# A change to a kernel

A Trainium2 kernel in raw Bass. Each change is traced through the code before it is run; then its result is given, and at the end why.

## The inputs

From the reference program:

~~~python
D_MODEL = 1024
BATCH = 1
SEQ = 256
DEPTH = 2
HEAD_DIM = 64
ATTN_SCALE = HEAD_DIM ** -0.5
ROPE_THETA = 10000.0
Q_BLOCK = 128
NEG_INF = -1e30
NORM_EPS = 1e-6
A_HEADS = D_MODEL // (4 * HEAD_DIM)
A_KV_HEADS = max(1, A_HEADS // 2)
A_WINDOW = 128
B_HEADS = D_MODEL // (4 * HEAD_DIM)
B_KV_HEADS = 1
CMP_STRIDE = 16
CMP_LEN = 2 * CMP_STRIDE
CMP_HIDDEN = 4 * HEAD_DIM
SLC_LEN = 64
SLC_TOPK = 16
NSA_WINDOW = 512
SLC_FORCED_SCORE = 1e9
C_HEAD_DIM = 128
C_HEADS = D_MODEL // (2 * C_HEAD_DIM)
CONV_WIDTH = 4
GDN_CHUNK = 64
D_FF_RAW = -(-8 * D_MODEL // 3)
D_FF = -(-D_FF_RAW // 256) * 256
A_Q = A_HEADS * HEAD_DIM
A_KV = A_KV_HEADS * HEAD_DIM
B_Q = B_HEADS * HEAD_DIM
B_KV = B_KV_HEADS * HEAD_DIM
B_GATES = 3 * B_HEADS
C_QK = C_HEADS * C_HEAD_DIM
MIX_WIDTH = A_Q + B_Q + C_QK
IN_SPLITS = (A_Q, A_KV, A_KV, B_Q, B_KV, B_KV, B_KV, B_KV, B_KV, B_KV, B_GATES, 3 * C_QK, C_QK, C_HEADS, C_HEADS)
IN_WIDTH = sum(IN_SPLITS)
N_HEADS = 16
A_HEADS_2 = 8
def setup_inputs(seed=0):
    out = dict(first_inputs(seed))
    for name, value in second_inputs(seed + 1).items():
        if name != "x":
            out[name + "_2"] = value
    return out
def setup_inputs(seed=0):
    import zlib
    import numpy as np
    out = dict(_drawn_inputs(seed))
    spreads = {}
    factors = {'attn_sinks': 5.828,
     'cmp_pe_k': 8.0,
     'cmp_pe_v': 3.861,
     'idx_k_norm_2': 3.211,
     'ffn_norm_2': 2.752,
     'conv_b_2': 2.769,
     'final_norm_2': 2.835}
    for name, (base, spread) in spreads.items():
        noise = np.random.default_rng([zlib.crc32(name.encode()), seed]).standard_normal(out[name].shape)
        drawn = base * np.exp(spread * noise) if base else spread * noise
        out[name] = jnp.asarray(drawn.astype(out[name].dtype))
    for name, factor in factors.items():
        out[name] = (out[name] * factor).astype(out[name].dtype)
    return out
~~~

## The kernel

This version passes the check below. Parts that the changes do not touch are left out, as marked.

~~~python
import concourse.bass as bass
from concourse import mybir
from contextlib import ExitStack
F32 = mybir.dt.float32
F32R = mybir.dt.float32r
ALU = mybir.AluOpType
ACT = mybir.ActivationFunctionType
AX = mybir.AxisListType
P = 128
S = 256
QT = S // P
D = 1024
KT = D // P
# ... lines 14 to 18 left out
CH = 512
HALF = KT * CH // 2
AHEAD = 3
ADA_L = 6 * D // CH
ADA = L1 * ADA_L
ADA_FIRST = 2 * D // CH
SLOTS = 3
# ... lines 26 to 42 left out
V1 = dict(norm_mix=(0, 8), norm_ffn=(8, 8), ada_b=(16, 48), conv=(64, 48), gnorm=(112, 128), sink=(240, 4),
# ... lines 44 to 54 left out
        self.eng, self.sem, self.n = eng, sem, 0
# ... lines 56 to 63 left out
def hybrid_then_mixture(nc, xT, c, vec1, vec2, consts, dist, table, ada, w_mix, w_tok, w_cmp, w_out, w_gu, w_dn,
# ... lines 65 to 70 left out
    ada_at = []
    KINDS = dict(columns=((2, 4), (1, 2, 3, 4)), tokens=((1, 3), (2, 3)), rows=((1, 3), (2, 3)),
                 down=((1, 2), (2,)), tail=((1, 4), (2, 3, 4)), compress=((), ()))
    def phase(name, kinds, size=HALF, ada_after=()):
        ph = phases[name] = dict(n0=count["chunk"], e0=count["event"], t0=count["tile"], u0=len(halves), chunks=len(kinds),
                                 at=[], kinds=kinds, tile_event=[])
        for j, kind in enumerate(kinds):
            ends, tiles = KINDS[kind]
            e, n = count["event"], count["chunk"]
            ph["at"].append(n)
            halves.extend((n, part, size, e + end) for part, end in enumerate(ends))
            ph["tile_event"].extend(e + t for t in tiles)
            count["event"] += ends[-1] if ends else 1
            chunk_end.append(("event", count["event"]))
            count["chunk"] += 1
            if j in ada_after:
                ada_chunks(1)
        count["tile"] = ph["t0"] + len(ph["tile_event"])
        ph["u1"] = len(halves)
    def ada_chunks(n):
        for _ in range(n):
            if late_ada(len(ada_at)):
                ada_at.extend([None] * (2 + ADA_FIRST))
            ada_at.append(count["chunk"])
            chunk_end.append(("sums", len(ada_at)))
            count["chunk"] += 1
    def late_ada(m):
        return ADA_L - 2 <= m < ADA_L + ADA_FIRST or m >= ADA - 2
    NEXT_ADA = (1, 3, 5, 7)
# ... lines 100 to 110 stand in the diff
    phase("even", ["columns", "columns", "tokens"] * 2 + ["columns"] * 2)
    phase("tail", ["tail"], KT * TAILW // 2)
    phase("o0", OUT)
    phase("up0", UP)
    phase("down0", DOWN, FT * P // 2)
    phase("odd", ["columns", "tokens"] + ["columns"] * 3 + ["tokens"])
    phase("o1", OUT)
    phase("up1", UP)
    phase("down1", DOWN, FT * P // 2)
# ... lines 120 to 127 stand in the diff
    late = [u for l in range(L1) for u in range(phases[f"out{l}"]["u0"], phases[f"out{l}"]["u0"] + AHEAD)]
    norm_input = [None, "out0", "dn0", "out1", "dn1", None, "o0", "down0", "o1", "down1"]
    in_place = 4
    split_norms = [n for n in range(len(norm_input) - 1) if n != in_place]
    norm_end = [KT * (n + 1 - (n >= in_place)) for n in range(len(norm_input))]
    ctx = ExitStack()
    with ctx:
        def sb(name, shape):
            return ctx.enter_context(nc.sbuf_tensor(name, shape, F32))
        def sem(name):
            return ctx.enter_context(nc.semaphore(name))
        first_byte = (nc.sbuf_base + 31) // 32 * 32
        ring = sb("ring", [P, SLOTS, KT * CH])
# ... lines 141 to 144 left out
        sizes = dict(ring=4 * SLOTS * KT * CH, h=4 * KT * S, mix=4 * KT * S, lg=4 * DEPTH * NG * S)
# ... lines 146 to 151 left out
        c_wide = sb("c_wide", [P, KT, 32])
# ... lines 153 to 174 left out
        w_lo = split_part("w_lo", "ring", 0, SLOTS, KT * CH)
# ... lines 176 to 193 left out
        conv = view(3108, 12, S)
# ... lines 195 to 229 left out
        acc = view(18432, 2, CH)
# ... lines 231 to 240 left out
        bank = ctx.enter_context(nc.psum_tensor("bank", [P, 8, 512], F32))
# ... lines 242 to 253 left out
            return ap.rearrange("p (a m) -> p a m", a=1).to_broadcast([ap.shape[0], n, ap.shape[1]])
        def along(ap, n):
            return ap.rearrange("p (m a) -> p m a", a=1).to_broadcast([ap.shape[0], ap.shape[1], n])
        first_in = sem("first_in")
        consts_in = sem("consts_in")
        tables_in = sem("tables_in")
        vec2_in = sem("vec2_in")
        c_loaded = sem("c_loaded")
        slot_in = [sem(f"slot_in{s}") for s in range(SLOTS)]
        gemm_ready = sem("gemm_ready")
        gemm_freed = sem("gemm_freed")
        c_ready = sem("c_ready")
# ... lines 266 to 272 stand in the diff
        sq_ready = sem("sq_ready")
        ssq_ready = sem("ssq_ready")
        std_ready = sem("std_ready")
        hn_ready = sem("hn_ready")
        h_hi_ready = sem("h_hi_ready")
        w_hi_ready = sem("w_hi_ready")
        w_lo_ready = sem("w_lo_ready")
        mix_hi_ready = sem("mix_hi_ready")
        mix_ready = sem("mix_ready")
        act_hi_ready = sem("act_hi_ready")
        hidden_ready = sem("hidden_ready")
        h_ready = sem("h_ready")
# ... lines 285 to 358 left out
        LO, HI = slice(0, HD), slice(HD, P)
        def hybrid_units(l):
            us = []
            for qt in range(QT):
                qs, w = slice(qt * P, qt * P + P), P * (qt + 1)
                rows = [(0, LO), (1, LO), (0, HI), (1, HI)]
                us.append(dict(
                    q=[rot[r, t, qs] for t, r in rows], k=[rot[r, 2, 0:w] for _, r in rows], w=w,
# ... lines 367 to 373 left out
            for qt in range(QT):
                qs, w = slice(qt * P, qt * P + P), P * (qt + 1)
# ... lines 376 to 394 left out
        def biased_units(q0, k0, v0, groups, bset, g0, sel, step=2):
            us = []
            for g in range(groups):
                for qt in range(QT):
                    qs, w = slice(qt * P, qt * P + P), P * (qt + 1)
                    rows = [(0, LO), (1, LO), (0, HI), (1, HI)]
                    head = [0, 2, 1, 3]
                    us.append(dict(
                        q=[qk2[r, q0 + step * g + t, qs] for t, r in rows],
                        k=[qk2[r, k0 + step * g + t, 0:w] for t, r in rows], w=w,
# ... lines 405 to 423 left out
        def _(sp):
            sp.dma_start(c_in[:, :], c).then_inc(c_loaded, 16)
            def load(n, src, size):
                if n >= SLOTS:
                    kind, value = chunk_end[n - SLOTS]
                    sp.wait_ge(gemm_ready if kind == "event" else acc_ready, value)
                sp.dma_start(ring[:, n % SLOTS, 0:size], src).then_inc(slot_in[n % SLOTS], 16)
            def load_phase(name, src, per_chunk, size):
# ... lines 432 to 436 left out
                if turns > 1:
                    with sp.Fori(0, turns) as i:
                        for j in range(SLOTS):
                            sp.wait_ge(gemm_ready, i * (SLOTS * per_chunk) + e0 + per_chunk * (j + 1))
                            sp.dma_start(ring[:, (n0 + j) % SLOTS, 0:size].rearrange("p (a n) -> p a n", a=1),
# ... lines 442 to 449 left out
            def load_ada(m):
                load(ada_at[m], ada[m], full)
            for l in range(L1):
                if l == 0:
                    for dst, src in ((dist_sb[:, :, :], dist), (table_sb[:, :], table)):
                        sp.dma_start(dst, src).then_inc(tables_in, 16)
                    load_ada(0)
                    load_ada(1)
                    for dst, src in ((x[:, :, :], xT), (cn[:, 0:CN_FIRST], consts[:, 0:CN_FIRST]),
                                     (v1[:, :, 0:V1_FIRST], vec1[:, :, 0:V1_FIRST])):
                        sp.dma_start(dst, src).then_inc(first_in, 16)
                    for m in range(2, ADA_FIRST):
                        load_ada(m)
                m = ADA_L * l + ADA_FIRST
                for j, at in enumerate(phases[f"conv{l}"]["at"]):
                    load(at, w_mix[l][j], full)
                    if l == j == 0:
# ... lines 467 to 481 stand in the diff
                    sp.dma_start(bias_wide, bass.AP(tensor=bias_dram.tensor, offset=0,
                                                    ap=[[BIAS_W, 32], [0, P], [1, BIAS_W]])).then_inc(wide_out, 16)
                load_phase(f"out{l}", w_out[l], 0, full)
                load_phase(f"gu{l}", w_gu[l], 4, full)
                load_phase(f"dn{l}", w_dn[l], 2, FT * P)
            for j in range(SLOTS):
                load(phases["even"]["n0"] + j, even_in[j], full)
            sp.wait_ge(wide_out, 16)
            sp.wait_ge(gemm_freed, phases["even"]["t0"])
            for a in range(2):
                skewed = bass.AP(tensor=bias_wide.tensor, offset=a * 16 * P * BIAS_W + P - 1,
                                 ap=[[BIAS_W - 1, P], [P * BIAS_W, 16], [1, S]])
# ... lines 494 to 508 left out
        def _(pe):
            def chunk_in(n):
                pe.wait_ge(slot_in[n % SLOTS], 16 * (n // SLOTS + 1))
# ... lines 512 to 546 left out
            def first_tiles(w, src, ready):
                (wh, wl), (xh, xl) = w, src
                for k in range(KT):
                    ready(k)
                    for m in range(2):
                        cs = slice(m * P, m * P + P)
# ... lines 553 to 556 left out
            def token_tile(out, w, lo, hi, src, qt, k0=0, ks=KT):
                (wh, wl), (xh, xl) = w, src
                qs = slice(qt * P, qt * P + P)
# ... lines 560 to 581 left out
                    for qt in range(QT):
                        if part == 0:
                            tile_free(name, j + qt)
                        last = token_tile(bank[:, (first_bank + j + qt) % 4, CH // 2 * part:CH // 2 * (part + 1)], w, 0, CH // 2,
                                          (hi_T, h_lo), qt)
                        if part == 1 or qt == QT - 1:
                            last.then_inc(gemm_ready, 1)
            def norm_sums(n):
                for k in range(KT):
                    if k % 2 == 0:
                        pe.wait_ge(sq_ready, 4 * n + k // 2 + 1)
                    last = nc.tensor.matmul(bank[:, 7, 0:S], const("ones"), h[:, k, :],
                                            start=(k == 0), stop=(k == KT - 1))
# ... lines 595 to 618 stand in the diff
                    for t in range(4):
                        at = MOD_COL + 4 * m + t
                        if ada_at[m] is not None:
                            sums_m, ones = acc[:, m % 2, :], const("pick")[:, 0:1]
                        else:
                            sums_m, ones = late_sums[:, m % 2, :], const("ones")[:, 0:1]
                        last = nc.tensor.matmul(bank[:, 7, at:at + 1], sums_m[:, t * P:t * P + P], ones,
                                                start=True, stop=True)
                    last.then_inc(mod_ready, 1)
            def scores(u):
                U = units[u]
                if U["woven"]:
                    pe.wait_ge(logits_done, u)
# ... lines 632 to 640 left out
                    last = nc.tensor.matmul(bank[:, U["bank"] + s // 2, (s % 2) * S:(s % 2) * S + U["w"]],
                                            U["q"][s], U["k"][s], start=True, stop=True)
# ... lines 643 to 654 left out
            def values(u):
# ... lines 656 to 660 left out
                for heads in U["pv"]:
                    for kt, n in tiles:
                        for lo, hi, rows, col, v in heads:
                            last = nc.tensor.matmul(
                                bank[rows, 6, col * P:(col + hi - lo) * P], v(kt), pT[0:n, u % 2, kt, lo * P:hi * P],
# ... lines 666 to 685 left out
            def token_major(l, part):
                pe.wait_ge(silu_ready, 3 * l + part + 1)
                for cc in range(2):
                    group(l, 2 * part + cc, [conv[:, 4 * part + hd, cc * P:cc * P + P] for hd in range(GH)])
# ... lines 690 to 695 left out
                else:
                    pe.wait_ge(g_arg, 3 * l + 3)
                nc.tensor.matmul(bank[:, 4 + t % 2, 0:S], const("rot"), raw[:, t, :], start=True, stop=True)\
                    .then_inc(rot_ready, 1)
            def log_decays(l):
                pe.wait_ge(g_ready, l + 1)
                pe.wait_ge(rope_done, 7 * l + 4)
                nc.tensor.matmul(bank[:, 7, 0:NCH], upper, small[:, 96:96 + NCH], start=True, stop=True)
                for ch in range(NCH):
                    last = nc.tensor.matmul(bank[:, 4 + ch // 4, (ch % 4) * P:(ch % 4) * P + P], gB[:, ch, :], upper,
                                            start=True, stop=True)
                last.then_inc(gc_ready, 1)
            def input_columns(l, ready):
# ... lines 709 to 721 stand in the diff
                    u = phases[f"tok{l}"]["u0"] + part
                    half_in(u)
                    for qt in range(QT):
                        last = token_tile(bank[:, qt, 0:TOKW], split_half(u, TOKW), 0, TOKW, src, qt,
                                          KT // 2 * part, KT // 2)
                        if part == 1 or qt == QT - 1:
# ... lines 728 to 753 stand in the diff
                    w = ring[:, nn % SLOTS, :].rearrange("p (k n) -> p k n", k=CMP_PAIRS)
                    for k in range(CMP_PAIRS):
                        rows = slice(32 * (k % 4), 32 * (k % 4) + 32)
                        last = nc.tensor.matmul(bank[rows, 6, S * kv:S * kv + S], xpe[:, kv, k, :], w[:, k, :],
                                                start=k < 4, stop=k >= CMP_PAIRS - 4, tile_position=(0, 32 * (k % 4)))
                    last.then_inc(gemm_ready, 1)
                pe.wait_ge(rope_done, 7 * (l + 1))
                scores(u0)
                pe.wait_ge(gemm_freed, phases[f"out{l}"]["t0"])
                pe.wait_ge(scaled, l + 1)
                lists = [[kb[:, 4 * cc + i, :] for i in range(4)] for cc in range(2)] \
                    + [[kn[:, 4 * cc + i, :] for i in range(4)] for cc in range(2)] \
                    + [[qn[:, 4 * cc + i, :] for i in range(4)] for cc in range(2)] + [[qd[:, i, :] for i in range(4)]]
# ... lines 767 to 785 left out
                for ht in range(2):
                    last = nc.tensor.matmul(bank[0:N_CMP, 6, 64:64 + HD], hid[:, 1, ht, :], w2v[:, ht, :],
                                            start=(ht == 0), stop=(ht == 1))
                last.then_inc(kc_ps_ready, 1)
                for lv in range(LEVELS):
                    here, there = (0, 2) if lv % 2 == 0 else (2, 0)
                    pe.wait_ge(mb_ready, l * LEVELS + lv + 1)
                    for half in range(2):
                        if lv:
                            pe.wait_ge(x_upd, l * 2 * LEVELS + 2 * (lv - 1) + half + 1)
                        for i in range(4):
                            ch = 4 * half + i
# ... lines 798 to 807 stand in the diff
                        if half:
                            there = here
                        for i in range(4):
                            ch = 4 * half + i
                            if lv < LEVELS - 1:
                                nc.tensor.matmul(bank[:, there, i * P:i * P + P], XT[:, ch, :], T1[:, ch, :],
                                                 start=True, stop=True)
                            last = nc.tensor.matmul(bank[:, there + 1, i * P:i * P + P], T1[:, ch, :], XT[:, ch, :],
                                                    start=True, stop=True)
                        last.then_inc(dx_ready, 1)
# ... lines 818 to 825 stand in the diff
                for ch in range(NCH):
                    nc.tensor.matmul(bank[:, ch // 4, (ch % 4) * P:(ch % 4) * P + P], XT[:, ch, :], vb[:, ch, :],
                                     start=True, stop=True)
                for i in range(GH):
                    last = nc.tensor.matmul(bank[:, 2, i * P:i * P + P], kbg[:, i, :], XT[:, GH + i, :],
                                            start=True, stop=True)
                last.then_inc(u_ready, 1)
                transposes(u0 + 7)
                pe.wait_ge(u_copied, l + 1)
                for i in range(GH):
                    last = nc.tensor.matmul(bank[:, 3, i * P:i * P + P], kd[:, i, :], U[:, i, :], start=True, stop=True)
                last.then_inc(state_ready, 1)
# ... lines 838 to 859 left out
            def up(name, first, m_next=None):
# ... lines 861 to 878 left out
                for j in range(SLOTS * turns, 11):
                    if m_next and j == SLOTS * turns:
                        modulations(m_next, m_next + 1)
                    one(j, u0 + 2 * j + 1, t0 + 4 * j - 3)
            def down(name, done):
                ph = phases[name]
                for j in range(KT):
                    if name == "dn0" and j in NEXT_ADA:
                        m = ADA_L + NEXT_ADA.index(j)
                        if m == ADA_L:
                            pe.wait_ge(mod_read, 2)
                        modulations(m, m + 1)
# ... lines 891 to 908 left out
            ada_dots(0)
            ada_dots(1)
            pe.wait_ge(first_in, 16 * 3)
            norm_sums(0)
            ada_dots(2)
            pe.wait_ge(std_ready, 1)
            modulations(0, ADA_FIRST - 1)
            ada_dots(ADA_FIRST - 1)
            modulations(ADA_FIRST - 1, ADA_FIRST)
            n = 0
            for l in range(L1):
# ... lines 920 to 923 left out
                m = ADA_L * l + ADA_FIRST
# ... lines 925 to 929 left out
                modulations(m + 6, m + 7)
# ... lines 931 to 933 left out
            def odd_layer(first):
# ... lines 935 to 957 left out
                def out_part(half, k0, k1, tiles=(0, 1)):
                    half_in(out["u0"] + half)
                    wh, wl = split_half(out["u0"] + half, CH // 2)
                    for m in tiles:
                        j = 2 * half + m
                        if k0 == 0 and OUT_BANKS[j] in OUT_BANKS[:j]:
                            pe.wait_ge(gemm_freed, out["t0"] + j - OUT_BANKS[:j][::-1].index(OUT_BANKS[j]))
                        cs = slice(m * P, m * P + P)
# ... lines 966 to 1031 left out
            for l, name in enumerate(("even", "odd")):
# ... lines 1033 to 1041 left out
                for nn, kind in enumerate(phases[name]["kinds"]):
                    if kind == "tokens":
# ... lines 1044 to 1086 left out
        def _(act):
# ... lines 1088 to 1106 left out
            def norm_high(n, shift=None):
                for k in range(KT):
                    act.wait_ge(hn_ready, KT * split_norms.index(n) + k + 1)
                    if shift is None:
                        ins = nc.scalar.activation(hi_T[:, k, :], h[:, k, :], ACT.Copy)
# ... lines 1112 to 1114 left out
            def high(u, turn=None, late_now=False):
                if u >= len(halves) or (u in late and not late_now):
                    return
                n, part, size, _ = halves[u]
                slot, arrived = n % SLOTS, 16 * (n // SLOTS + 1)
                if part == 0:
                    act.wait_ge(slot_in[slot], arrived if turn is None else turn * 16 + arrived)
                if u >= AHEAD:
                    used = halves[u - AHEAD][3]
                    act.wait_ge(gemm_ready, used if turn is None else turn * (4 * SLOTS) + used)
                nc.scalar.activation(w_hi[:, u % AHEAD, 0:size], ring[:, slot, part * size:(part + 1) * size], ACT.Copy)\
                    .then_inc(w_hi_ready, 1)
            def late_high(l, u0, u1):
# ... lines 1128 to 1143 stand in the diff
            def exps(u):
                U, b = units[u], units[u]["b"]
                act.wait_ge(logits_done, u + 1)
                for s in range(NG):
                    last = nc.scalar.activation(U["lg"][:, s, 0:U["w"]], U["lg"][:, s, 0:U["w"]], ACT.Exp,
                                                bias=negm[:, b, s:s + 1], accum_out=sums[:, b, s:s + 1])
                if U["sink"] is not None:
                    last = nc.scalar.activation(esink[:, b, :], esink[:, b, :], ACT.Exp)
                last.then_inc(exps_done, 1)
            def copy_pt(u):
                act.wait_ge(trans_ready, u + 1)
                if u >= 2:
                    act.wait_ge(pv_done, u - 1)
                for kt, m in key_tiles(u):
                    last = nc.scalar.activation(pT[0:m, u % 2, kt, :], bank[0:m, 4 + kt, :], ACT.Copy)
# ... lines 1159 to 1169 left out
            def take_conv(l, t):
                act.wait_ge(gemm_ready, phases[f"conv{l}"]["tile_event"][t])
                nc.scalar.activation(conv_in[:, t, 3:3 + S], bank[:, t % 4, 0:S], ACT.Copy)
                nc.scalar.activation(conv[:, t, :], bank[:, t % 4, 0:S], ACT.Copy,
                                     scale=vec(l, "conv")[:, 36 + t:37 + t]).then_inc(gemm_freed, 1)
            def four(ap):
                return ap.rearrange("p (a n) -> p a n", a=4)
            def rows_of(l, part):
                for cc in range(2):
                    j, b = 2 * part + cc, 4 + cc
                    act.wait_ge(gt_ready, 15 * l + j + 1)
                    if part < 2:
                        for i in range(GH):
                            at = 128 + NCH * part + GH * cc + i
                            ch.mark(nc.scalar.activation(sq_tok[:, GH * cc + i, :], bank[:, b, i * P:i * P + P], ACT.Square,
                                                         accum_out=small[:, at:at + 1]))
                        nc.scalar.activation(tok[:, part, GH * cc:GH * cc + GH, :], four(bank[:, b, :]), ACT.Copy)\
                            .then_inc(gt_copied, 1)
                    else:
                        for i in range(GH):
                            at = 160 + GH * cc + i
                            last = nc.scalar.activation(vb[:, GH * cc + i, :], bank[:, b, i * P:i * P + P], ACT.Copy,
                                                        scale=small[:, at:at + 1])
                        last.then_inc(gt_copied, 1)
            def input_columns(l):
                m = ADA_L * l + ADA_FIRST
                u0, name = phases[f"conv{l}"]["u0"], f"in{l}"
# ... lines 1197 to 1206 stand in the diff
                conv_silu(l, 0)
                conv_half(4)
# ... lines 1209 to 1215 stand in the diff
                act.wait_ge(gemm_freed, phases[f"in{l}"]["t0"])
                for qt in range(QT):
                    nc.scalar.activation(small[:, 16 * qt:16 * qt + 12], tokp[:, qt, GATES:GATES + 12], ACT.Exp, scale=-1.0)
                    last = nc.scalar.activation(small[:, 16 * qt + 12:16 * qt + 16], tokp[:, qt, B_COL:B_COL + 4],
                                                ACT.Exp, scale=-1.0)
                last.then_inc(gate_exp, 1)
                high(u0 + 7 + AHEAD)
                rows_of(l, 1)
                conv_silu(l, 2)
                raw_half(0)
                act.wait_ge(g_arg, 3 * l + 1)
                nc.scalar.activation(small[:, 64:64 + NCH], small[:, 64:64 + NCH], ACT.Exp)
                nc.scalar.activation(small[:, 88:92], vec(l, "a_log"), ACT.Exp).then_inc(g_fun, 1)
                rows_of(l, 2)
                act.wait_ge(g_arg, 3 * l + 2)
                nc.scalar.activation(small[:, 64:64 + NCH], small[:, 64:64 + NCH], ACT.Ln).then_inc(g_fun, 1)
                ch.wait()
# ... lines 1233 to 1245 stand in the diff
                def group(j, dst):
                    act.wait_ge(gt_ready, 15 * l + j + 1)
                    nc.scalar.activation(dst, four(bank[:, (j - 6) % 4, :]), ACT.Copy).then_inc(gt_copied, 1)
                act.wait_ge(gemm_ready, phases[f"cmp{l}"]["e0"] + 2)
                nc.scalar.activation(cmp_part, bank[:, 6, :], ACT.Copy).then_inc(cmp_rows, 1)
                for cc in range(2):
                    group(6 + cc, kbqT[:, GH * cc:GH * cc + GH, 0, :])
                for cc in range(2):
                    group(8 + cc, knT[:, GH * cc:GH * cc + GH, :])
                for cc in range(2):
                    group(10 + cc, kbqT[:, GH * cc:GH * cc + GH, 1, :])
                group(12, qdT)
                act.wait_ge(cmp_sums, l + 1)
                nc.scalar.activation(hid[:, :, :, :].rearrange("p a b n -> p (a b) n"),
                                     bank[:, 7, 0:64].rearrange("p (a n) -> p a n", a=4)[:, :, 0:N_CMP], ACT.Silu)\
                    .then_inc(hid_ready, 1)
                exps(u0)
                act.wait_ge(kc_ps_ready, l + 1)
                nc.scalar.activation(kcT[:, :], bank[:, 6, 0:N_CMP], ACT.Copy)
                nc.scalar.activation(vc[:, :], bank[0:N_CMP, 6, 64:64 + HD], ACT.Copy).then_inc(kc_ready, 1)
                for lv in range(LEVELS):
                    for half in range(2 if lv else 0):
# ... lines 1268 to 1278 stand in the diff
                act.wait_ge(u_ready, l + 1)
                for half in range(2):
                    nc.scalar.activation(U[:, 4 * half:4 * half + 4, :], four(bank[:, half, :]), ACT.Copy)
                nc.scalar.activation(wT, four(bank[:, 2, :]), ACT.Copy).then_inc(u_copied, 1)
                copy_pt(u0 + 7)
                act.wait_ge(state_ready, l + 1)
                nc.scalar.activation(st, four(bank[:, 3, :]), ACT.Copy).then_inc(state_copied, 1)
                late_high(l, 2, AHEAD)
                for cc in range(2):
                    act.wait_ge(o_ready, 2 * l + cc + 1)
                    for i in range(GH):
                        at = GH * cc + i
                        ch.mark(nc.scalar.activation(sq_tok[:, at, :], bank[:, 1 + cc, i * P:i * P + P], ACT.Square,
                                                     accum_out=small[:, 144 + at:145 + at]))
                    ch.wait()
                    at = slice(152 + GH * cc, 156 + GH * cc)
                    nc.scalar.activation(small[:, at], small[:, 144 + GH * cc:148 + GH * cc], ACT.Sqrt,
                                         bias=const("eps"), scale=1.0 / GD).then_inc(o_std, 1)
                    if cc == 0:
                        act.wait_ge(o_evac, evacs_before(stages[f"hybrid{l}"][1]))
                        nc.scalar.activation(hi_T[:, 0:4, :], mix[:, 0:4, :], ACT.Copy).then_inc(mix_hi_ready, 1)
                for cc in range(2):
                    act.wait_ge(gt_ready, 15 * l + 14 + cc)
                    nc.scalar.activation(hi_T[:, 4:8, cc * P:cc * P + P], four(bank[:, (3, 0)[cc], :]), ACT.Copy)\
                        .then_inc(mix_hi_ready, 1)
            def conv_silu(l, part):
                act.wait_ge(conv_ready, 3 * l + part + 1)
                nc.scalar.activation(conv[:, 4 * part:4 * part + 4, :], conv[:, 4 * part:4 * part + 4, :], ACT.Silu)\
                    .then_inc(silu_ready, 1)
            def hidden_high(j):
                at = slice(2 * j, 2 * j + 2) if isinstance(j, int) else bass.ds(j * 2, 2)
                nc.scalar.activation(act_hi[:, at, :], act_T[:, at, :], ACT.Copy).then_inc(act_hi_ready, 1)
            act.wait_ge(c_loaded, 16)
            nc.scalar.activation(c_wide[:, :, :], along(c_in[:, :], 32), ACT.Silu)
            nc.scalar.activation(c_silu[:, :], c_in[:, :], ACT.Silu).then_inc(c_ready, 1)
            act.wait_ge(tab_ready, 1)
            for a in range(2):
                nc.scalar.activation(tab_rows[:, a, :], bank[0:16, a, 0:BIAS_W], ACT.Copy).then_inc(tab_copied, 1)
# ... lines 1317 to 1320 left out
            for m in range(ADA_FIRST):
                ada_rows(m)
            n = 0
            for l in range(L1):
                m = ADA_L * l + ADA_FIRST
# ... lines 1326 to 1357 left out
            def odd_layer():
# ... lines 1359 to 1368 left out
                def mix_high_odd(tiles, units_done):
                    act.wait_ge(o_evac, evacs_before(units_done))
                    nc.scalar.activation(mix_hi_odd[:, tiles, :], mix[:, tiles, :], ACT.Copy).then_inc(mix_hi_ready, 1)
# ... lines 1372 to 1393 left out
                mix_high_odd(slice(0, 4), u0 + 4)
# ... lines 1395 to 1399 left out
                mix_high_odd(slice(4, 6), u0 + 6)
                copy_pt(u0 + 7)
                mix_high_odd(slice(6, KT), u0 + 8)
# ... lines 1403 to 1405 left out
            for l, name in enumerate(("even", "odd")):
# ... lines 1407 to 1413 left out
                for nn, kind in enumerate(() if l else phases[name]["kinds"]):
                    if kind == "tokens":
# ... lines 1416 to 1448 left out
                def mix_high(tiles, units_done):
                    act.wait_ge(o_evac, evacs_before(units_done))
                    nc.scalar.activation(hi_T[:, tiles, :], mix[:, tiles, :], ACT.Copy).then_inc(mix_hi_ready, 1)
                if l == 0:
                    attention(name, lambda: mix_high(slice(0, MIX_EARLY), stages[name][1] - 2))
                    mix_high(slice(MIX_EARLY, KT), stages[name][1])
# ... lines 1455 to 1459 left out
                def value_chunk(j, turn=None):
# ... lines 1461 to 1466 left out
                    for b in range(2):
                        act.wait_ge(gemm_ready, step + ph["e0"] + 4 * j + 2 * b + 2)
                        act.wait_ge(act_ready, products)
                        for half in range(2):
                            at = 4 * j + 2 * b + half if turn is None else turn * (4 * SLOTS) + 4 * j + 2 * b + half
                            at = slice(at, at + 1) if turn is None else bass.ds(at, 1)
# ... lines 1473 to 1488 left out
        def _(dve):
# ... lines 1490 to 1501 left out
            def normalise(n, scale, shift=None):
# ... lines 1503 to 1506 left out
                for k in range(KT):
                    dve.wait_ge(h_hi_ready, KT * split_norms.index(n) + k + 1)
# ... lines 1509 to 1518 left out
            def low(u, turn=None):
# ... lines 1520 to 1522 left out
                at = slice(part * size, (part + 1) * size)
                dve.wait_ge(w_hi_ready, u + 1 if turn is None else turn * (2 * SLOTS) + u + 1)
                V.tensor_tensor(w_lo[:, n % SLOTS, at], ring[:, n % SLOTS, at], w_hi[:, u % AHEAD, 0:size].bitcast(F32),
# ... lines 1526 to 1534 left out
            def hidden_low(j, done):
                dve.wait_ge(act_hi_ready, done)
                at = slice(2 * j, 2 * j + 2) if isinstance(j, int) else bass.ds(j * 2, 2)
# ... lines 1538 to 1649 left out
            def blocks(l):
                ch(V.memset(xpe[:, :, :, :], 0.0))
                dve.wait_ge(gemm_freed, phases[f"in{l}"]["t0"] + 8)
                for kv, pe_name in enumerate(("pe_k", "pe_v")):
                    for two, rows in enumerate((LO, HI)):
                        base = raw[rows, 6 + kv, :].rearrange("p (n q a) -> p a q n", q=8, a=2)[:, two]
                        for hf in range(2):
                            last = V.tensor_tensor(
                                xpe[rows, kv, 8 * hf:8 * hf + 8, 0:N_CMP], base[:, :, hf:hf + N_CMP],
                                along(vec(l, pe_name)[rows, 8 * hf:8 * hf + 8], N_CMP), ALU.add)
                    last.then_inc(xpe_ready, 1)
            def convolution(l, part):
                cw = vec(l, "conv").rearrange("p (j t) -> p j t", j=4)
                dve.wait_ge(gemm_freed, phases[f"conv{l}"]["t0"] + 4 * part + 4)
                for tap in range(3):
                    if tap:
                        ch.wait()
                    for t in range(4 * part, 4 * part + 4):
                        ins = V.scalar_tensor_tensor(out=conv[:, t, :], in0=conv_in[:, t, tap:tap + S],
                                                     scalar=cw[:, tap, t:t + 1], in1=conv[:, t, :],
# ... lines 1670 to 1674 left out
            def input_columns(l):
                u0 = phases[f"conv{l}"]["u0"]
# ... lines 1677 to 1708 left out
            def mixing(l):
# ... lines 1710 to 1722 left out
                for lv in range(LEVELS):
                    there = 0 if lv % 2 else 2
                    for half in range(2):
                        hs = slice(4 * half, 4 * half + 4)
# ... lines 1727 to 1751 left out
                for cc in range(2):
                    dve.wait_ge(o_std, 2 * l + cc + 1)
                    at = slice(152 + GH * cc, 156 + GH * cc)
# ... lines 1755 to 1761 left out
                    if cc == 0:
                        mix_low(3 * l + 1, slice(0, 4), slice(0, S))
                for cc in range(2):
                    cs = slice(cc * P, cc * P + P)
# ... lines 1766 to 1768 left out
            def residual(name, gate):
                ph = phases[name]
                each = 2 if ph["kinds"][0] == "down" else 1
                for k in range(KT):
                    if name == "dn0" and k == KT - 1:
                        dve.wait_ge(mod_ready, ADA_L + ADA_FIRST)
                        modulation(1, 0, ADA_FIRST)
# ... lines 1776 to 1799 left out
            def modulation(l, m0, m1, read=None):
                at = MOD_COL + 4 * ADA_L * l
# ... lines 1802 to 1817 left out
            for l in range(L1):
                if l:
                    ch(V.memset(conv_in[:, :, 0:3], 0.0))
                if l == 0:
                    dve.wait_ge(first_in, 16 * 3)
                    low(0)
                    dve.wait_ge(mod_ready, ADA_FIRST)
                    modulation(0, 0, ADA_FIRST)
# ... lines 1826 to 1828 left out
                m = ADA_L * l + ADA_FIRST
                input_columns(l)
                mixing(l)
                dve.wait_ge(mod_ready, m + 6)
                modulation(l, ADA_FIRST, ADA_L - 2)
# ... lines 1834 to 1838 left out
                def gate_chunk(j, turn=None):
                    step = 0 if turn is None else turn * (4 * SLOTS)
                    tiles = 0 if turn is None else turn * (2 * SLOTS)
                    for b in range(2):
# ... lines 1843 to 1845 left out
                        at = slice(at, at + 1) if turn is None else bass.ds(at, 1)
# ... lines 1847 to 1858 left out
                dve.wait_ge(mod_ready, m + 8)
                modulation(l, ADA_L - 2, ADA_L, mod_read)
                residual(f"dn{l}", mod[:, l, 40:48])
                n += 2
            def odd_layer():
# ... lines 1864 to 1892 left out
                mix_low_odd(3 * L1 + 3, slice(0, 4))
# ... lines 1894 to 1899 left out
                mix_low_odd(3 * L1 + 4, slice(4, 6))
                evac(u0 + 6)
                evac(u0 + 7)
                mix_low_odd(3 * L1 + 5, slice(6, KT))
# ... lines 1904 to 1907 left out
            for l, name in enumerate(("even", "odd")):
# ... lines 1909 to 1938 left out
                if l == 0:
                    attention(name, [lambda: highest(1, 0, 4), lambda: highest(1, 4, 8)],
                              lambda: mix_low(3 * L1 + 1, slice(0, MIX_EARLY), slice(0, S)))
                    mix_low(3 * L1 + 2, slice(MIX_EARLY, KT), slice(0, S))
# ... lines 1943 to 1947 left out
                def value_chunk(j, turn=None):
                    step = 0 if turn is None else turn * (4 * SLOTS)
                    tiles = 0 if turn is None else turn * (2 * SLOTS)
                    for b in range(2):
                        dve.wait_ge(cv_ready, tiles + FT * l + 2 * j + b + 1)
                        for tap in (1, 0):
                            shift = 2 - tap
                            for half in range(2):
                                at = 4 * j + 2 * b + half
                                at = slice(at, at + 1) if turn is None else bass.ds(turn * (4 * SLOTS) + at, 1)
# ... lines 1958 to 1964 left out
                    for b in range(2):
# ... lines 1966 to 1968 left out
                        at = slice(at, at + 1) if turn is None else bass.ds(turn * (2 * SLOTS) + at, 1)
# ... lines 1970 to 1982 left out
        def _(pool):
# ... lines 1984 to 1997 left out
            def low(u):
                n, part, size, _ = halves[u]
                at = slice(part * size, (part + 1) * size)
                pool.wait_ge(w_hi_ready, u + 1)
                G.tensor_tensor(w_lo[:, n % SLOTS, at], ring[:, n % SLOTS, at], w_hi[:, u % AHEAD, 0:size].bitcast(F32),
                                ALU.subtract).then_inc(w_lo_ready, 1)
            def weigh(m):
                pool.dma_start(ada_late, ada[m].rearrange("p (k n) -> p k n", k=KT)).then_inc(late_in, 16)
                pool.wait_ge(late_in, 16 * (ada_alone.index(m) + 1))
# ... lines 2007 to 2009 left out
                pool.wait_ge(mod_ready, m - 1)
                G.tensor_tensor(late_sums[:, m % 2, :], ada_late[:, 0, :], ada_late[:, 1, :], ALU.add).then_inc(acc_ready, 1)
                pool.wait_ge(acc_ready, m + 1)
            pool.wait_ge(c_ready, 1)
            for l in range(L1):
# ... lines 2015 to 2033 left out
                for m in ada_alone[(2 + ADA_FIRST) * l:(2 + ADA_FIRST) * (l + 1)]:
# ... lines 2035 to 2157 left out
~~~

## The check

Each version is built for the chip and then run in the instruction-level simulator with its race detector on. The run must end, and the outputs must be finite and agree with the reference within bounds. A version can fail by a data race, a semaphore race, a deadlock, NaN or inf, wrong values, a read of memory that it has not written, or a refusal by the build. The simulator fills memory that was never written with NaN and refuses most reads of bytes that still belong to an earlier tile.

## Change 1, to the kernel above

~~~diff
--- before.py
+++ after.py
@@ -100,11 +100,10 @@
     UP, DOWN, OUT = ["columns"] * 11, ["down"] * 8, ["columns"] * 2
     ada_chunks(ADA_FIRST)
     for l in range(L1):
-        phase(f"conv{l}", ["columns"] * 3, ada_after=(2,))
+        phase(f"conv{l}", ["columns"] * 3, ada_after=(0, 1, 2))
         phase(f"tok{l}", ["rows"], KT * TOKW // 2)
-        phase(f"in{l}", ["columns"] * 2 + ["tokens"], ada_after=(1,))
+        phase(f"in{l}", ["columns"] * 2 + ["tokens"], ada_after=(0, 1, 2))
         phase(f"cmp{l}", ["compress"] * 2)
-        ada_chunks(4)
         phase(f"out{l}", OUT)
         phase(f"gu{l}", UP)
         phase(f"dn{l}", DOWN, FT * P // 2)
@@ -120,8 +119,6 @@
     ada_at.extend([None] * 2)
     ada_alone = [m for m in range(ADA) if ada_at[m] is None]
     on_pe = [m for m in range(ADA) if ada_at[m] is not None]
-    def halves_before(m):
-        return 4 * (m // ADA_L) + m % ADA_L - ADA_FIRST - 2
     def ada_bank(m):
         i = m % ADA_L
         return i + 2 if i < ADA_FIRST else 6
@@ -266,7 +263,6 @@
         x_ready = sem("x_ready")
         acc_ready = sem("acc_ready")
         rows_ready = sem("rows_ready")
-        half_copied = sem("half_copied")
         mod_ready = sem("mod_ready")
         late_in = sem("late_in")
         mod_read = sem("mod_read")
@@ -467,15 +463,12 @@
                         for dst, src in ((cn[:, CN_FIRST:CNW], consts[:, CN_FIRST:CNW]),
                                          (v1[:, :, V1_FIRST:V1W], vec1[:, :, V1_FIRST:V1W])):
                             sp.dma_start(dst, src).then_inc(consts_in, 16)
-                load_ada(m)
+                    load_ada(m + j)
                 load(phases[f"tok{l}"]["n0"], w_tok[l], KT * TOKW)
                 for j, at in enumerate(phases[f"in{l}"]["at"]):
                     load(at, w_mix[l][3 + j], full)
-                    if j == 1:
-                        load_ada(m + 1)
+                    load_ada(m + 3 + j)
                 load_phase(f"cmp{l}", w_cmp[l], 0, full)
-                for j in range(2, 6):
-                    load_ada(m + j)
                 if l == 0:
                     sp.dma_start(v2[:, :, :], vec2).then_inc(vec2_in, 16)
                     sp.wait_ge(tab_out, 16)
@@ -595,24 +588,14 @@
                 last.then_inc(ssq_ready, 1)
             def ada_dots(m):
                 chunk_in(ada_at[m])
+                if m >= ADA_FIRST:
+                    pe.wait_ge(acc_ready, m)
                 w = ring[:, ada_at[m] % SLOTS, :].rearrange("p (k n) -> p k n", k=KT)
                 for k in range(KT):
                     rows = slice(32 * (k % 4), 32 * (k % 4) + 32)
                     last = nc.tensor.matmul(bank[rows, ada_bank(m), :], c_wide[:, k, :], w[:, k, :],
                                             start=k < 4, stop=k >= 4, tile_position=(0, 32 * (k % 4)))
                 last.then_inc(rows_ready, 2)
-            def half_dots(m, half):
-                if half == 0:
-                    chunk_in(ada_at[m])
-                    pe.wait_ge(acc_ready, m)
-                else:
-                    pe.wait_ge(half_copied, halves_before(m) + 1)
-                w = ring[:, ada_at[m] % SLOTS, :].rearrange("p (k n) -> p k n", k=KT)
-                for k in range(KT):
-                    rows = slice(32 * (k % 4), 32 * (k % 4) + 32)
-                    last = nc.tensor.matmul(bank[rows, 7, 0:S], c_wide[:, k, :], w[:, k, half * S:half * S + S],
-                                            start=k < 4, stop=k >= 4, tile_position=(0, 32 * (k % 4)))
-                last.then_inc(rows_ready, 1)
             def modulations(m0, m1):
                 for m in range(m0, m1):
                     pe.wait_ge(acc_ready, m + 1)
@@ -709,13 +692,17 @@
                 m = ADA_L * l + ADA_FIRST
                 conv_name, name, src = f"conv{l}", f"in{l}", (hi_T, h_lo)
                 columns_chunk(conv_name, 0, 0, src, ready)
+                ada_dots(m)
                 columns_chunk(conv_name, 1, 4, src)
+                ada_dots(m + 1)
+                modulations(m, m + 1)
                 columns_chunk(conv_name, 2, 8, src, parts=(0,))
                 if l == 0:
                     pe.wait_ge(consts_in, 16 * 2)
                 token_major(l, 0)
                 columns_chunk(conv_name, 2, 8, src, parts=(1,))
-                ada_dots(m)
+                ada_dots(m + 2)
+                modulations(m + 1, m + 2)
                 for qt in range(QT):
                     tile_free(f"tok{l}", qt)
                 for part in range(2):
@@ -728,26 +715,30 @@
                             last.then_inc(gemm_ready, 1)
                 token_major(l, 1)
                 columns_chunk(name, 0, 0, src, first_bank=2, parts=(0,))
-                modulations(m, m + 1)
                 token_major(l, 2)
                 columns_chunk(name, 0, 0, src, first_bank=2, parts=(1,))
+                ada_dots(m + 3)
+                modulations(m + 2, m + 3)
                 rotate(l, 0)
                 rotate(l, 1)
                 columns_chunk(name, 1, 4, src, first_bank=2, parts=(0,))
                 rotate(l, 2)
                 rotate(l, 3)
                 columns_chunk(name, 1, 4, src, first_bank=2, parts=(1,))
-                ada_dots(m + 1)
+                ada_dots(m + 4)
+                modulations(m + 3, m + 4)
                 log_decays(l)
                 tokens_chunk(name, 2, 8, 2, parts=(0,))
                 rotate(l, 4)
                 rotate(l, 5)
                 tokens_chunk(name, 2, 8, 2, parts=(1,))
-                modulations(m + 1, m + 2)
+                ada_dots(m + 5)
+                modulations(m + 4, m + 5)
             def mixing(l):
                 m = ADA_L * l + ADA_FIRST
                 u0 = stages[f"hybrid{l}"][0]
                 pe.wait_ge(xpe_ready, 2 * (l + 1))
+                pe.wait_ge(acc_ready, m + 6)
                 for kv in range(2):
                     nn = phases[f"cmp{l}"]["n0"] + kv
                     chunk_in(nn)
@@ -798,10 +789,8 @@
                             last = nc.tensor.matmul(bank[:, here + half, i * P:i * P + P], MbT[:, lv % 2, ch, :],
                                                     X[:, ch, :] if lv else ident, start=True, stop=True)
                         last.then_inc(t1_ready, 1)
-                    if 2 <= lv <= 5:
-                        modulations(m + lv, m + lv + 1)
-                    if 1 <= lv <= 4:
-                        half_dots(m + 1 + lv, 0)
+                    if lv == 1:
+                        modulations(m + 5, m + 6)
                     transposes(u0 + lv)
                     for half in range(2 if lv else 0):
                         pe.wait_ge(t1_copied, l * 2 * (LEVELS - 1) + 2 * (lv - 1) + half + 1)
@@ -818,8 +807,6 @@
                     if lv == 0:
                         pe.wait_ge(kc_ready, l + 1)
                     values(u0 + lv)
-                    if 1 <= lv <= 4:
-                        half_dots(m + 1 + lv, 1)
                     if lv + 2 < len(range(*stages[f"hybrid{l}"])):
                         scores(u0 + lv + 2)
                 pe.wait_ge(x_upd, (l + 1) * 2 * LEVELS)
@@ -1128,16 +1115,10 @@
                 for u in range(u0, u1):
                     high(phases[f"out{l}"]["u0"] + u, late_now=True)
             def ada_rows(m):
-                act.wait_ge(rows_ready, 2 * on_pe.index(m) + 2)
+                act.wait_ge(rows_ready, 2 * (on_pe.index(m) + 1))
                 if m >= 2:
                     act.wait_ge(mod_ready, m - 1)
                 nc.scalar.activation(acc[:, m % 2, :], bank[:, ada_bank(m), :], ACT.Copy).then_inc(acc_ready, 1)
-            def ada_half(m, half):
-                act.wait_ge(rows_ready, 2 * on_pe.index(m) + half + 1)
-                if half == 0:
-                    act.wait_ge(mod_ready, m - 1)
-                nc.scalar.activation(acc[:, m % 2, half * S:half * S + S], bank[:, 7, 0:S], ACT.Copy)\
-                    .then_inc(acc_ready if half else half_copied, 1)
             def take(name, j, dst, src, func=ACT.Copy):
                 act.wait_ge(gemm_ready, phases[name]["tile_event"][j])
                 nc.scalar.activation(dst, src, func).then_inc(gemm_freed, 1)
@@ -1197,10 +1178,14 @@
                 def conv_half(i):
                     take_conv(l, 2 * i)
                     take_conv(l, 2 * i + 1)
+                    if i % 2:
+                        ada_rows(m + i // 2)
                     high(u0 + i + AHEAD)
                 def raw_half(i):
                     for t in (2 * i, 2 * i + 1):
                         take(name, t, raw[:, t, :], bank[:, (t + 2) % 4, 0:S])
+                    if i % 2:
+                        ada_rows(m + 3 + i // 2)
                     high(u0 + 8 + i + AHEAD)
                 for i in range(4):
                     conv_half(i)
@@ -1209,7 +1194,6 @@
                 rows_of(l, 0)
                 conv_half(5)
                 conv_silu(l, 1)
-                ada_rows(m)
                 high(u0 + 6 + AHEAD)
                 for qt in range(QT):
                     take(f"tok{l}", qt, tokp[:, qt, :], bank[:, qt, 0:TOKW])
@@ -1233,13 +1217,13 @@
                 nc.scalar.activation(small[:, 128:144], small[:, 128:144], ACT.Sqrt, bias=const("eps")).then_inc(g_fun, 1)
                 for i in range(1, 4):
                     raw_half(i)
-                ada_rows(m + 1)
                 act.wait_ge(g_arg, 3 * l + 3)
                 nc.scalar.activation(Dm, Dm, ACT.Exp)
                 nc.scalar.activation(small[:, 112:112 + NCH], small[:, 104:104 + NCH], ACT.Exp)
                 nc.scalar.activation(small[:, 120:120 + NCH], small[:, 120:120 + NCH], ACT.Exp).then_inc(g_fun, 1)
                 for qt in range(QT):
                     take(name, 8 + qt, z[:, qt, :], bank[:, 2 + qt, :], ACT.Silu)
+                ada_rows(m + 5)
             def mixing(l):
                 m = ADA_L * l + ADA_FIRST
                 u0 = stages[f"hybrid{l}"][0]
@@ -1268,11 +1252,7 @@
                         act.wait_ge(t1_ready, l * 2 * LEVELS + 2 * lv + half + 1)
                         nc.scalar.activation(T1[:, 4 * half:4 * half + 4, :],
                                              four(bank[:, (2 if lv % 2 else 0) + half, :]), ACT.Copy).then_inc(t1_copied, 1)
-                    if 1 <= lv <= 4:
-                        ada_half(m + 1 + lv, 0)
                     copy_pt(u0 + lv)
-                    if 1 <= lv <= 4:
-                        ada_half(m + 1 + lv, 1)
                     exps(u0 + lv + 1)
                     if lv >= 5:
                         late_high(l, lv - 5, lv - 4)
~~~

### Trace

1. Hunks in order.
 - Phases: `ada_after=(0, 1, 2)` for conv and in; `ada_chunks(4)` goes.
 - `halves_before` and the semaphore `half_copied` go.
 - SP: `load_ada(m + j)` after each conv chunk and `load_ada(m + 3 + j)` after each in chunk (ring slots, `slot_in`).
 - PE: `ada_dots` gains an `acc_ready` wait; `half_dots` (bank 7, columns 0:256) goes.
 - PE `input_columns`: dots m..m+5 in bank 6, modulations m..m+4 in bank 7. Mixing waits `acc_ready` m+6; modulation m+5 moves to lv 1.
 - ACT: `ada_half` goes; `ada_rows` follows odd conv and raw halves, and the z takes.

2. Do chunk numbers and loads agree? ADA_FIRST = 4, ADA_L = 12. With conv0 = c: c+1 ada m, c+2 conv1, c+3 m+1, c+4 conv2, c+5 m+2, c+6 tok, c+7 in0, c+8 m+3, c+9 in1, c+10 m+4, c+11 in2, c+12 m+5, c+13 and c+14 cmp, c+15 out. SP issues this same order. There are 15 chunks before out, as formerly (3+1+1+2+1+1+2+4), so later slots and Fori residues stay. Events per phase are unchanged.

3. Does `ada_at` skip correctly? Layer 0 appends 4..9, length 10. The next `ada_chunks(1)` sees `late_ada(10)`, extends six None to 16, then appends m = 16 = 12+4. Layer 1 fills 16..21 and the last two None give 24. `on_pe.index(16)` is 10, so `ada_rows(16)` waits `rows_ready` 22; eleven dots of 2 each give 22. These agree.

4. Can ACT's lookahead wait for a slot that only a later ACT instruction frees? Chunk n loads after chunk n-3 ends, and an ada chunk ends at `acc_ready` m+1.
 - i=1: takes 2 and 3, `ada_rows(m)`, then `high(u0+4)` = chunk c+4, needing c+1, just issued.
 - i=3: `ada_rows(m+1)`, then `high(u0+6)` = c+6, needing c+3, just issued.
 - i=5: `ada_rows(m+2)`, then `high(u0+8)` = c+7, needing conv2.
 - `high(u0+10)` = c+9 needs tok. SP first loads c+8, needing `acc_ready` m+3, already given.
 - raw 1: `ada_rows(m+3)`, then `high(u0+12)` = c+11, needing c+8.
 - raw 3: `ada_rows(m+4)`; `high(u0+14)` is in `late` and returns.
 - c+12 needs in1; cmp needs `acc_ready` m+5 and in2; out needs `acc_ready` m+6. All come earlier.

5. At layer entry, `high(u0+2)` now names chunk c+2 at conv1, after an ada chunk. In layer 0 c = 4, so chunk 6 needs `acc_ready` 4. Could it precede `ada_rows(3)`? Even `high(0)` on chunk 4 needs `acc_ready` 2, whose `ada_rows(1)` sits in the unbroken loop `for m in range(ADA_FIRST)`. The highs must therefore follow that loop, where 4 is reached. In layer 1, chunk c+2 needs the last dn0 chunk; `high(u0+2)` already waits for half u0-1, which ends that chunk. No cycle forms.

6. PE against ACT.
 - `ada_dots(m)` waits `acc_ready` m: 4 is reached before conv; 16 is reached through Pool's m=15, whose modulation precedes.
 - `ada_dots(m+1)` waits for `ada_rows(m)`, after take 3; PE has already finished those tiles and dots m.
 - `ada_rows(m+2)` needs `mod_ready` m+1, and `modulations(m)` precedes conv2.
 - `ada_dots(m+2)` follows conv2 part 1, as ACT expects after takes 10 and 11.
 - `ada_rows(m+3)` needs modulation m+1, before tok. `ada_rows(m+4)` needs modulation m+2, placed after dots m+3.
 - Last, `ada_rows(m+5)` needs modulation m+3, before `log_decays`; dots m+5 wait `acc_ready` m+5 from raw 3.
 Neither queue waits for the other's future.

7. `log_decays` needs `g_ready` and four ropes. Does ACT reach its contribution? Its `g_fun` work for `log_decays` and the four ropes precedes raw 1..3, and the dots these need, m+3 and m+4, both come before `log_decays`. ACT's wait on `g_arg` 3l+3 comes after raw 3. Closed.

8. Bank 6. Each dots waits `acc_ready` m, meaning ACT finished copying the previous rows. The first mixing writer is cmp at `bank[rows, 6, ...]`, guarded by `pe.wait_ge(acc_ready, m + 6)`. Conv and in tiles use banks 0..3, and token groups and rotations use 4 and 5. For layer 1, dots 16 follow conv0, whose input depends on the finished dn0 residual, well after the last hybrid evacuation.

9. Bank 7: the Trainium skill's PSUM page says two engines on one bank and quadrant collide even at different columns. Modulations m..m+3 now run in the conv and in phases. Earlier readers are the norm statistic and DVE's `modulation`; conv0 input cannot be ready until both are done. `log_decays` output is read by DVE; modulation m+4 comes after `rotate(l, 4)` and its `pe.wait_ge(g_arg, 3 * l + 3)`, where a modulation stood before. The DVE read itself is in left-out lines. At lv 1, ACT's read for `hid` precedes `kc_ps_ready`, since those matmuls consume `hid`. Each modulation is a closed start/stop group, and a start clears bits only, so finished columns keep their data until DVE reads after `mod_ready` m+6.

10. `acc[:, m % 2]`: `ada_rows(m)` waits `mod_ready` m-1, so PE has read m-2. The half buffering goes entirely and `half_copied` has no printed user left. `acc` is a view at 18432, written earlier in layer 1 than before; its neighbours are in left-out lines, while dn operands are dead by then.

11. Could Pool's `acc_ready` increment for m=10 overtake ACT's for m=9, fooling a wait? Pool waits `mod_ready` 9, given by modulation 8, with rows 9 pending nearby. The old version had modulation 8 and half 9 equally adjacent at lv 4. Pool's preceding lines 2015-2033 and 2007-2009 are left out. ACT's increment now comes before mixing rather than at lv 4, so an ordering tied to later mixing work holds more strongly; nothing printed shows a loss.

12. `w_lo` and ring slots: `high` waits on `slot_in` for the new chunk, which implies chunk n-3 ended; `low` waits on `w_hi_ready`. Interposed ada chunks keep this relation.

13. Weighing: slot and semaphore chains close with real counts, and bank 6 and `acc` have explicit guards. The riskiest new access is dots m+5 in bank 6 just before cmp, closed by `pe.wait_ge(acc_ready, m + 6)`. Residual doubt lies in Pool's unseen order and view aliasing. The forecast is a pass.

Verdict before the run: it passes the check (chance of passing: 86 in 100).

### Result

The version passed the check. It also gave the right result on a Trainium2 chip.

## Why change 1 passed

A near version deadlocked:

~~~text
DeadlockException: Deadlock detected!
simulate(): machine quiescent with 64 timeline(s) still parked — deadlock:
  core 0 I-10489: parked on SemWait { wait: SyncWait { sync_type: semaphore, id: 107, ant_name: Some("slot_in2"), wait_mode: sem_ge_imm, wait_value: Some(48), wait_reg: None }, receive_overhead_ns: 4 }
  core 0 I-12827: parked on SemWait { wait: SyncWait { sync_type: semaphore, id: 122, ant_name: Some("w_hi_ready"), wait_mode: sem_ge_imm, wait_value: Some(5), wait_reg: None }, receive_overhead_ns: 7 }
[cut]
~~~

From that version to this one:

~~~diff
--- before.py
+++ after.py
@@ -1179,20 +1179,20 @@
                     take_conv(l, 2 * i)
                     take_conv(l, 2 * i + 1)
+                    if i % 2:
+                        ada_rows(m + i // 2)
                     high(u0 + i + AHEAD)
                 def raw_half(i):
                     for t in (2 * i, 2 * i + 1):
                         take(name, t, raw[:, t, :], bank[:, (t + 2) % 4, 0:S])
+                    if i % 2:
+                        ada_rows(m + 3 + i // 2)
                     high(u0 + 8 + i + AHEAD)
                 for i in range(4):
                     conv_half(i)
-                    if i == 2:
-                        ada_rows(m)
                 conv_silu(l, 0)
                 conv_half(4)
-                ada_rows(m + 1)
                 rows_of(l, 0)
                 conv_half(5)
                 conv_silu(l, 1)
-                ada_rows(m + 2)
                 high(u0 + 6 + AHEAD)
                 for qt in range(QT):
@@ -1218,6 +1218,4 @@
                 for i in range(1, 4):
                     raw_half(i)
-                    if i > 1:
-                        ada_rows(m + 1 + i)
                 act.wait_ge(g_arg, 3 * l + 3)
                 nc.scalar.activation(Dm, Dm, ACT.Exp)
~~~

ACT looks ahead into ring slots whose release depends on ACT itself. The rule is in the code: `load` for chunk n first waits for `chunk_end[n - SLOTS]`, and for an ada chunk that is `acc_ready`, which ACT raises in `ada_rows`.

In layer 0 conv0 is chunk 4, ada m=4 is chunk 5 and conv2 is chunk 8. Chunk 8 uses slot 2 and arrives at 16*(8//3+1) = 48. At i=1, `high(u0 + i + AHEAD)` is half 4, part 0 of chunk 8. Its load needs `acc_ready` 5, given by `ada_rows(4)`. The passing version issues `ada_rows(m + i // 2)` before that `high`.

The near version issued it only after `conv_half(2)`. ACT then waited for a load that waited for ACT. The message fits: I-10489 is parked on `slot_in2` at 48, and I-12827 on `w_hi_ready` at 5, the value `low(4)` waits for. The message names no engines, so assigning these to ACT and a `low` caller is likely, not stated.

Two later places have the same form, not run alone. Half 6 at i=3 is chunk 10, needing `ada_rows(m + 1)`, which came after `conv_half(4)`. In `raw_half(1)`, half u0+12 needs `ada_rows(m + 3)`, which came after `raw_half(2)`.

The trace in hindsight. Step 4 decided it: it asked whether ACT's lookahead can wait for a slot that only a later ACT instruction frees, and closed i=1, i=3 and raw 1 with the right chunks. Step 13 names `pe.wait_ge(acc_ready, m + 6)` as guarding the riskiest access, but the near run failed in step 4's cycle.

Left-out lines carried parts of step 5 (where the first `high` calls stand), step 9 (DVE's read of bank 7, the branch in `rotate`), step 10 (neighbours of `acc`) and step 11 (Pool's lines before its increment). The simulator pass shows no fault found there in that run. The chip result was right, though that does not prove an order on every schedule.

To carry over. When chunks released by one engine are interleaved into a ring which that engine also prefetches from, compute for each prefetch the chunk SLOTS earlier, and check that the engine's own release of it is issued before the prefetch wait.
